# A change to a kernel

A Trainium2 kernel in Tile for eight cores. Each change is traced through the code before it is run; then its result is given, and at the end why.

## The inputs

From the reference program:

~~~python
D_MODEL = 1024
BATCH = 1
SEQ = 1024
DEPTH = 2
N_A = DEPTH // 2
N_B = DEPTH - N_A
HEAD_DIM = 64
MIX_WIDTH = D_MODEL
MEM_LEN = 256
MEM_HEADS = 4
MEM_WIDTH = MEM_HEADS * HEAD_DIM
MAIN_WIDTH = MIX_WIDTH - MEM_WIDTH
POOL_WINDOWS = (2, 4, 8, 16)
POOL_GROUPS = len(POOL_WINDOWS)
POOL_GROUP_DIM = MAIN_WIDTH // POOL_GROUPS
SWA_Q_HEADS = MAIN_WIDTH // HEAD_DIM
SWA_KV_HEADS = 4
SWA_GROUP = SWA_Q_HEADS // SWA_KV_HEADS
KV_WIDTH = 2 * SWA_KV_HEADS * HEAD_DIM
MEM_KV_WIDTH = 2 * MEM_WIDTH
WINDOW = 128
BLOCK = 128
D_FF = 4 * D_MODEL
EPS = 1e-6
kernel_name = "yoco_pool_swa_sink_hybrid"
_drawn_inputs = setup_float32
def setup_float32(seed: int = 0) -> dict:
    key = jax.random.key(0)
    ks = jax.random.split(key, 20)
    f32 = jnp.float32
    def nrm(k, shape, scale):
        return jax.random.normal(k, shape, f32) * scale
    def gain(k, shape):
        return 1.0 + 0.02 * jax.random.normal(k, shape, f32)
    return {
        "x": nrm(ks[0], (BATCH, SEQ, D_MODEL), 1.0),
        "mem": nrm(ks[1], (BATCH, MEM_LEN, D_MODEL), 1.0),
        "norm_mix": gain(ks[2], (DEPTH, D_MODEL)),
        "w_in": nrm(ks[3], (DEPTH, D_MODEL, MIX_WIDTH), D_MODEL ** -0.5),
        "pool_w": nrm(ks[4], (N_A, POOL_GROUPS, POOL_GROUP_DIM, POOL_GROUP_DIM), POOL_GROUP_DIM ** -0.5),
        "pool_scale": gain(ks[5], (N_A, MAIN_WIDTH)),
        "kv_norm": gain(ks[6], (D_MODEL,)),
        "w_kv": nrm(ks[7], (D_MODEL, KV_WIDTH), D_MODEL ** -0.5),
        "k_norm": gain(ks[8], (HEAD_DIM,)),
        "q_norm": gain(ks[9], (N_B, HEAD_DIM)),
        "sinks": nrm(ks[10], (N_B, SWA_Q_HEADS), 0.5),
        "mem_norm": gain(ks[11], (DEPTH, D_MODEL)),
        "w_mem_kv": nrm(ks[12], (DEPTH, D_MODEL, MEM_KV_WIDTH), D_MODEL ** -0.5),
        "mem_q_norm": gain(ks[13], (DEPTH, HEAD_DIM)),
        "mem_k_norm": gain(ks[14], (DEPTH, HEAD_DIM)),
        "w_out": nrm(ks[15], (DEPTH, MIX_WIDTH, D_MODEL), MIX_WIDTH ** -0.5),
        "norm_mlp": gain(ks[16], (DEPTH, D_MODEL)),
        "w_up": nrm(ks[17], (DEPTH, D_MODEL, D_FF), D_MODEL ** -0.5),
        "w_down": nrm(ks[18], (DEPTH, D_FF, D_MODEL), D_FF ** -0.5),
    }
def setup_float32(seed=0):
    import zlib
    import numpy as np
    out = dict(_drawn_inputs(seed))
    spreads = {}
    factors = {'norm_mix': 3.985,
     'pool_scale': 4.198,
     'kv_norm': 8.0,
     'k_norm': 8.0,
     'q_norm': 8.0,
     'sinks': 200.0,
     'mem_norm': 8.0,
     'mem_q_norm': 8.0,
     'mem_k_norm': 8.0,
     'norm_mlp': 2.696}
    for name, (base, spread) in spreads.items():
        noise = np.random.default_rng([zlib.crc32(name.encode()), seed]).standard_normal(out[name].shape)
        drawn = base * np.exp(spread * noise) if base else spread * noise
        out[name] = __import__('jax').numpy.asarray(drawn.astype(out[name].dtype))
    for name, factor in factors.items():
        out[name] = (out[name] * factor).astype(out[name].dtype)
    return out
def setup_inputs():
    return {k: jnp.asarray(v).astype(jnp.bfloat16) for k, v in setup_float32(0).items()}
~~~

## The kernel

This version passes the check below. Parts that the changes do not touch are left out, as marked.

~~~python
from contextlib import ExitStack
from concourse import bass, mybir
from concourse.libnrt import PhysicalAddress
from concourse.replica_groups import get_dma_mask_from_physical, logical_to_physical_core_id
F32 = mybir.dt.float32
F16 = mybir.dt.float16
BF = mybir.dt.bfloat16
ACT = mybir.ActivationFunctionType
OP = mybir.AluOpType
AX = mybir.AxisListType
EPS = 1e-6
NEG = -1.0e30
def input_shard_spec():
    return {
        "w_up": (None, None, "hbm"),
        "w_down": (None, "hbm", None),
        "pool_w": (None, "hbm", None, None),
        "pool_scale": (None, "hbm"),
        "sinks": (None, "hbm"),
    }
def kernel(tc, ins, outs):
    with ExitStack() as es:
        _body(tc, ins, outs, es)
def _body(tc, ins, outs, es):
# ... lines 25 to 32 left out
    def mm_ps(name):
        tag = {"q_ps": "kq", "mk_ps": "kq", "kv_ps": "kq", "s_ps": "mm", "o_ps": "mm", "st_ps": "mm", "ms_ps": "mm",
               "v_ps": "mm", "mv_ps": "mm"}.get(name, "z")
        return ps.tile([128, 512], F32, name=name, tag=tag, bufs=2)
    def tr_ps(name):
        return ps.tile([128, 8, 128], F16, name=name, tag="tr", bufs=2)
# ... lines 39 to 41 left out
    recvs = {(k, b, n): per.tile([128, 512], F16, name=f"rc_{k}{b}{n}") for k in "od" for b in (1, 0) for n in (0, 1)}
    kvo = [per.tile([128, 512], F16, name=f"kvo{b}") for b in range(2)]
    kvr = [per.tile([128, 512], F16, name=f"kvr{b}") for b in range(2)]
    gat = [per.tile([128, 3, 1024], BF, name=f"gat{b}") for b in range(2)]
    NX = 22
    slot = [0]
    wi = [wts.tile([128, 8, 384], BF, name="wi0", tag="wi"), None]
    wq = [wts.tile([128, 8, 128], BF, name="wq0", tag="wq"), None]
    wmk = [wts.tile([128, 8, 2, 128], BF, name="wmk0", tag="wmk0"), wts.tile([128, 8, 2, 128], BF, name="wmk1")]
    wo = [wts.tile([128, 4, 1024], BF, name="wo0", tag="wo"), None]
    wb = wts.tile([128, 4, 384], BF, name="wb")
    grow = cst.tile([32, 128], BF, name="grow")
    grow2 = cst.tile([70, 128], BF, name="grow2")
    G_MIX, G_MEM = (0, 8), (16, 24)
    G_MLP, G_KV, G_PS, G_MQ, G_MK, G_Q, G_K = (32, 40), 48, 56, 96, 98, 100, 101
    act.dma_start(out=grow[0:16, :], in_=ins["norm_mix"][:, :].rearrange("l (c p) -> (l c) p", p=128))
    act.dma_start(out=grow[16:32, :], in_=ins["mem_norm"][:, :].rearrange("l (c p) -> (l c) p", p=128))
    xs = [per.tile([128, 1024], BF, name=f"x{b}", tag=f"xk{b}") for b in range(2)]
    xh = per.tile([32, 1024], BF, name="xh", tag="fin0")
    mem_sb = [per.tile([128, 1024], BF, name=f"mem{c}", tag=f"sb{c}") for c in range(2)]
# ... lines 62 to 68 left out
    ids = cst.tile([128, 8], F32, name="ids")
    gp.iota(ids[:], [[1, 8]], base=0, channel_multiplier=0, allow_small_or_imprecise_dtypes=True)
    par = cst.tile([128, 4, 2], F32, name="par")
    gp.iota(par[:], [[0, 4], [1, 2]], base=0, channel_multiplier=0, allow_small_or_imprecise_dtypes=True)
    idc = cst.tile([128, 2], F32, name="idc")
    eps = cst.tile([128, 1], F32, name="eps")
    gp.memset(eps[:], EPS)
    ident = cst.tile([128, 128], F16, name="ident")
# ... lines 77 to 79 left out
    identb = cst.tile([128, 128], BF, name="identb")
# ... lines 81 to 83 left out
    iot = cst.tile([128, 128], F32, name="iot")
    gp.iota(iot[:], [[1, 128]], base=0, channel_multiplier=-1, allow_small_or_imprecise_dtypes=True)
    tok1 = cst.tile([128, 16], F32, name="tok1")
# ... lines 87 to 95 left out
    sink_raw = cst.tile([128, 6], BF, name="sink_raw")
# ... lines 97 to 102 left out
    def after(d, ins, why):
        tc.add_manual_dep(d.ins, ins.ins.name,
                          mybir.DependencyInfo(mybir.DependencyClass.Sync, mybir.DependencyReason.DATA), reason=why)
    def load(out_, in_):
        depth = ahead[0]
        d = sp.dma_start(out=out_, in_=in_)
        inflight.append(d)
        if gate:
            after(d, gate.pop(), "an exchange goes first")
        if len(inflight) > depth:
            after(d, inflight[-1 - depth], "bounded queue ahead of the exchanges")
    def load_wi(l):
        v = ins["w_in"][l].rearrange("(c p) n -> p c n", p=128)
        if l == 0:
            load(wq[0][:], v[:, :, bass.ds(t_ * 128 + 768, 128)])
            load(wi[l][:], v[:, :, bass.ds(t_ * 384, 384)])
        else:
            wi[1] = wts.tile([128, 8, 384], BF, name="wi1", tag="wi")
            wq[1] = wts.tile([128, 8, 128], BF, name="wq1", tag="wq")
            for i in range(3):
                for a in range(2):
                    load(wi[1][:, :, 128 * i + 64 * a:128 * i + 64 * a + 64], v[:, :, bass.ds(t_ * 384 + 192 * a + 64 * i, 64)])
            load(wq[1][:], v[:, :, bass.ds(t_ * 128 + 768, 128)])
    def load_pair_cols(dst, src):
        v = src.rearrange("(c p) n -> p c n", p=128)
        for a in range(2):
            load(dst[:, :, a, :], v[:, :, bass.ds(t_ * 128 + 256 * a, 128)])
    def load_wo(l):
        v = ins["w_out"][l]
        if l == 1:
            wo[1] = wts.tile([128, 4, 1024], BF, name="wo1", tag="wo")
        if l == 0:
            load(wo[l][:, 0:3, :], v[bass.ds(t_ * 384, 384), :].rearrange("(c p) n -> p c n", p=128))
        else:
            for a in range(2):
                load(wo[l][64 * a:64 * a + 64, 0:3, :], v[bass.ds(t_ * 384 + 192 * a, 192), :].rearrange("(c p) n -> p c n", p=64))
        load(wo[l][:, 3, :], v[bass.ds(t_ * 128 + 768, 128), :])
    wu = [[None] * 8, [None] * 8]
    wd = [[None] * 8, [None] * 8]
    def load_up(l, rng=range(8)):
        v = ins["w_up"][l].rearrange("(c p) n -> p c n", p=128)
        for i in rng:
            wu[l][i] = wts.tile([128, 8, 256], BF, name=f"wu{l}_{i}", tag=f"wu{i}")
            load(wu[l][i][:], v[:, :, 256 * i:256 * i + 256])
    def load_down(l):
        v = ins["w_down"][l].rearrange("(i c p) (a n) -> a i p c n", p=128, c=4, a=2)
        for i in range(8):
            wd[l][i] = wts.tile([128, 4, 512], BF, name=f"wd{l}_{i}", tag=f"wd{i}")
            load(wd[l][i][:], v[i // 4, i % 4])
# ... lines 152 to 162 left out
    def xchg(dst, src, step, exp_ns=1500):
        i = slot[0]
        slot[0] += 1
        for arm in tc.SwitchCoreId([mybir.EngineType.Pool], n=128):
            L = arm.logical
# ... lines 168 to 176 left out
    def kv_send(b):
        i = slot[0]
        slot[0] += 1
        for arm in tc.SwitchCoreId([mybir.EngineType.Pool], n=128):
            L = arm.logical
# ... lines 182 to 193 left out
    def gather(b, n, src):
        i = slot[0]
        slot[0] += 1
        for arm in tc.SwitchCoreId([mybir.EngineType.Pool], n=128):
            L = arm.logical
            base, r = L - L % 8, L % 8
            tgt = logical_to_physical_core_id(base)
            pa = PhysicalAddress.from_phys(tgt)
            if r >= 2 and r % 2 == n:
                hs = slice(512 * n, 512 * n + 512)
                coll[0].remote_dma(gat[b][:, r // 2 - 1, hs], src[:, hs], remote_sem=coll[0].sems[i], pid=pa.pnc,
                                   routing_id=pa.rid, dma_engine_mask=get_dma_mask_from_physical(arm.pa.phys, tgt))
            if r == 0:
                tot = sum(get_dma_mask_from_physical(logical_to_physical_core_id(base + q), tgt).bit_count()
                          for q in range(2 + n, 8, 2))
                coll[0].wait_inc(coll[0].sems[i], tot, acquire=[gat[b][:, :, 512 * n:512 * n + 512]], expected_ns=2000)
    gc1 = cst.tile([128, 32], F32, name="gc1")
    gc2 = cst.tile([128, 70], F32, name="gc2")
    kg = cst.tile([128, 3], F32, name="kg")
    def gain_tables():
        dve.tensor_copy(out=grow2[64:70, 64:128], in_=grow2[64:70, 0:64])
        gt2_ps = ps.tile([128, 128], BF, name="gt2_ps", tag="tr", bufs=2)
        pe.transpose(gt2_ps[:, 0:70], grow2[:], identb[0:70, 0:70])
        dve.tensor_copy(out=gc2[:], in_=gt2_ps[:, 0:70])
        dve.scalar_tensor_tensor(out=kg[:, 0:2], in0=gcol(G_MQ, 2), scalar=0.125, in1=gcol(G_MK, 2),
                                 op0=OP.mult, op1=OP.mult)
        dve.scalar_tensor_tensor(out=kg[:, 2:3], in0=gcol(G_Q, 1), scalar=0.125, in1=gcol(G_K, 1),
                                 op0=OP.mult, op1=OP.mult)
    def gcol(base, cnt):
        return gc1[:, base:base + cnt] if base < 32 else gc2[:, base - 32:base - 32 + cnt]
    def gb(base, n=128, cnt=8):
        return gcol(base, cnt).unsqueeze(2).to_broadcast([128, cnt, n])
    def small(name, n=1):
        return wk.tile([128, n], F32, name=name, tag=name, bufs=4)
    uid = [0]
    def keep(n=1):
        uid[0] += 1
        return cst.tile([128, n], F32, name=f"k{uid[0]}")
    class Stats:
        def __init__(self, n=128):
            self.n, self.ss, self.t = n, keep(2), {}
        def half(self, src, i):
            n = self.n
            junk = wk.tile([128, 512], BF, name="junk", tag="junk", bufs=1)
            act.activation(out=junk[0:n, :], in_=src[:, 512 * i:512 * i + 512], func=ACT.Square, scale=1.0 / 32,
                           accum_out=self.ss[0:n, i:i + 1])
        def full(self, src):
            n = self.n
            junk = wk.tile([128, 1024], BF, name="junkf", tag="part", bufs=2)
            act.activation(out=junk[0:n, :], in_=src[:], func=ACT.Square, scale=1.0 / 32, accum_out=self.ss[0:n, 0:1])
        def close(self, whole=False):
            n = self.n
            ms, ln = self.t["ms"], self.t["ln"] = keep(), keep()
            if whole:
                self.t["ms"] = ms = self.ss[:, 0:1]
            else:
                dve.tensor_tensor(out=ms[0:n, :], in0=self.ss[0:n, 0:1], in1=self.ss[0:n, 1:2], op=OP.add)
            act.activation(out=ln[0:n, :], in_=ms[0:n, :], func=ACT.Ln, bias=eps[0:n, :])
        def need(self, *keys):
            n, ln = self.n, self.t["ln"]
            for key in keys:
# ... lines 255 to 261 left out
                elif key == "dg":
                    et = small("et")
                    dve.tensor_scalar(out=et[:], in0=self.t["ms"][:], scalar1=EPS, scalar2=EPS, op0=OP.add, op1=OP.mult)
                    t = self.t[key] = wk.tile([128, 128], BF, name="dg", tag="dg", bufs=6)
                    dve.tensor_scalar(out=t[:], in0=ident[:], scalar1=et[:], scalar2=None, op0=OP.mult)
        def __getitem__(self, key):
            return self.t[key][0:self.n, :]
    class Transposer:
        def __init__(self, src, n, idn):
            self.src, self.n, self.idn, self.tp = src, n, idn, [None, None]
        def pe(self, hf):
            n = self.n
            tp = self.tp[hf] = ps.tile([128, 4, 128], self.src.dtype, name="tp", tag="tr", bufs=2)
            for c in range(4):
                k = 4 * hf + c
                pe.transpose(tp[:, c, 0:n], self.src[0:n, 128 * k:128 * k + 128], self.idn[0:n, 0:n])
        def evac(self, hf, dst, g0):
            dve.tensor_tensor(out=dst[:, 4 * hf:4 * hf + 4, :], in0=self.tp[hf][:, :, 0:self.n],
                              in1=gb(g0 + 4 * hf, self.n, 4), op=OP.mult)
    def proj_T(dst_ps, wfn, xT, tsl):
        for c in range(8):
            pe.matmul(dst_ps, wfn(c), xT[:, c, tsl], start=(c == 0), stop=(c == 7))
    class KeyNorm:
        def __init__(self, kps, sts, col, dst):
            self.kps, self.sts, self.col, self.dst, self.n = kps, sts, col, dst, 128 * len(sts)
        def square(self):
            self.sq = wk.tile([128, 256], BF, name="ksq", tag="ksq")
            act.activation(out=self.sq[:, 0:self.n], in_=self.kps, func=ACT.Square)
        def mean(self):
            self.mp = mm_ps("ms_ps")
            for i, st in enumerate(self.sts):
                sl = slice(128 * i, 128 * i + 128)
                pe.matmul(self.mp[:, sl], bdo[:], self.sq[:, sl], start=True, stop=False)
                pe.matmul(self.mp[:, sl], onesb[:], st.t["dg"][:], start=False, stop=True)
        def rsqrt(self):
            n = self.n
            self.rk = wk.tile([128, 256], F32, name="rk", tag="rk")
            act.activation(out=self.rk[:, 0:n], in_=self.mp[:, 0:n], func=ACT.Ln)
            act.activation(out=self.rk[:, 0:n], in_=self.rk[:, 0:n], func=ACT.Exp, scale=-0.5)
        def apply(self):
            for a in range(2):
                pr = slice(64 * a, 64 * a + 64)
                dve.scalar_tensor_tensor(out=self.dst[pr, a, :], in0=self.kps[pr], scalar=kg[pr, self.col:self.col + 1],
                                         in1=self.rk[pr, 0:self.n], op0=OP.mult, op1=OP.mult)
    def halves(ap):
        return ap.rearrange("p (x y) -> p x y", y=64)[:, ::3, :]
    class Queries:
        def __init__(self, nt, st):
            self.nt, self.st, self.qps = nt, st, mm_ps("q_ps" if nt > 1 else "q0_ps")
        def proj(self, i, wfn, xT):
            proj_T(self.qps[:, 128 * i:128 * i + 128], wfn, xT, slice(0, 128))
        def square(self):
            n = 128 * self.nt
            self.sq = wk.tile([128, 512], BF, name="qsq", tag="qsq")
            act.activation(out=self.sq[:, 0:n], in_=self.qps[:, 0:n], func=ACT.Square)
        def mean(self):
            n = 128 * self.nt
            self.sp = mm_ps("st_ps")
            pe.matmul(self.sp[:, 0:n], bdo[:], self.sq[:, 0:n], start=True, stop=False)
            pe.matmul(self.sp[:, 0:n], onesb[:], self.st.t["dg"][:].unsqueeze(1).to_broadcast([128, self.nt, 128]),
                      start=False, stop=True)
        def rsqrt(self):
            n = 128 * self.nt
            self.rq = wk.tile([128, 512], F32, name="rq", tag="zr")
            act.activation(out=self.rq[:, 0:n], in_=self.sp[:, 0:n], func=ACT.Ln)
            act.activation(out=self.rq[:, 0:n], in_=self.rq[:, 0:n], func=ACT.Exp, scale=-0.5)
        def apply(self):
            n = 128 * self.nt
            self.qT = wk.tile([128, 512], F16, name="qT", tag="qT", bufs=3)
            dve.tensor_tensor(out=self.qT[:, 0:n], in0=self.qps[:, 0:n], in1=self.rq[:, 0:n], op=OP.mult)
    class Unit:
        def finish_p(self, other=None):
            dve.reciprocal(out=self.sm[:], in_=self.sm[:])
            for a, eng in ((1, other or dve), (0, dve)):
                eng.tensor_scalar(out=self.e[:, a, 0:256], in0=self.e[:, a, 0:256], scalar1=self.sm[:, a:a + 1],
                                  scalar2=None, op0=OP.mult)
        def turn(self):
            self.tp = ps.tile([128, 4, 128], F16, name="ptp", tag="tr", bufs=2)
            for a in range(2):
                for c in range(2):
                    pe.transpose(self.tp[:, 2 * a + c, :], self.e[:, a, 128 * c:128 * c + 128], ident[:])
        def turn_evac(self):
            self.pT = wk.tile([128, 4, 128], F16, name="pT", tag="pT", bufs=3)
            act.copy(out=self.pT[:], in_=self.tp[:])
        def pv(self):
            self.o = mm_ps("o_ps")
            for k in range(4):
                a, c = k // 2, k % 2
                pe.matmul(self.o[:, 0:128], self.values(c, a), self.pT[:, k, :], start=(k == 0), stop=(k == 3))
        def out(self):
            dve.tensor_copy(out=self.dst, in_=self.o[:, 0:128])
    class MemUnit(Unit):
        def __init__(self, l, q, tile_, dst):
            self.l, self.q, self.t, self.dst = l, q, tile_, dst
        def values(self, c, a):
            return mvp[self.l][:, c, 128 * a:128 * a + 128]
        def scores(self):
            self.s = mm_ps("s_ps")
            pe.matmul(self.s[:], self.q.qT[:, 128 * self.t:128 * self.t + 128],
                      mkp[self.l][:].rearrange("p a m -> p (a m)"), start=True, stop=True)
        def logits(self):
            self.s3 = self.s[:].rearrange("p (a m) -> p a m", a=2)
            self.nb = small("mnb", 2)
            dve.tensor_reduce(out=self.nb[:], in_=self.s3, axis=AX.X, op=OP.max, negate=True)
        def exps(self):
            self.e = wk.tile([128, 2, 260], F16, name="se", tag="se", bufs=3)
            self.sm = small("ssm", 2)
            for a in range(2):
                act.activation(out=self.e[:, a, 0:256], in_=self.s3[:, a, :], func=ACT.Exp, bias=self.nb[:, a:a + 1],
                               accum_out=self.sm[:, a:a + 1])
    sbt = [per.tile([128, 2, 260], F32, name=f"sbt{i}", tag=f"sb{i}") for i in range(3)]
    class SwaUnit(Unit):
        def __init__(self, b, i, q, dst):
            self.b, self.i, self.q, self.dst = b, i, q, dst
        def values(self, c, a):
            return (kvr, kvo)[c][self.b][:, 256 + 128 * a:384 + 128 * a]
        def scores(self):
            self.s = mm_ps("s_ps")
            b, qT = self.b, self.q.qT[:, 128 * self.i:128 * self.i + 128]
            pe.matmul(self.s[:, 256:512], qT, kvo[b][:, 0:256], start=True, stop=True)
            pe.matmul(self.s[:, 0:256], qT, kvr[b][:, 0:256], start=True, stop=(b == 0))
            if b == 1:
                pe.matmul(self.s[:, 0:256], onesb[0:1, :], fmr[:].unsqueeze(1).to_broadcast([1, 2, 128]),
                          start=False, stop=True)
        def logits(self):
            s4 = self.s[:].rearrange("p (k a m) -> p a k m", k=2, a=2)
            sb = sbt[self.i]
            self.ng = small("sng", 2)
            for a in range(2):
                dve.tensor_tensor_reduce(out=sb[:, a, 0:256].rearrange("p (k m) -> p k m", k=2), in0=s4[:, a],
                                         in1=bias[:, 2 * self.i + a], scale=-1.0,
                                         scalar=nsink[:, 3 * a + self.i:3 * a + self.i + 1],
                                         op0=OP.add, op1=OP.min, accum_out=self.ng[:, a:a + 1])
        def exps(self):
            sb = sbt[self.i]
            self.e = wk.tile([128, 2, 260], F16, name="se", tag="se", bufs=3)
            self.sm = small("ssm", 2)
            for a in range(2):
                act.activation(out=self.e[:, a, 0:257], in_=sb[:, a, 0:257], func=ACT.Exp, scale=-1.0,
                               bias=self.ng[:, a:a + 1], accum_out=self.sm[:, a:a + 1])
    h = [per.tile([128, 1024], F32, name=f"h{b}") for b in range(2)]
    h16 = [per.tile([128, 1024], F16, name=f"hh{b}") for b in range(2)]
    zT = [per.tile([128, 16, 128], BF, name=f"zT{b}", tag=f"z{b}") for b in range(2)]
    xT_ = [per.tile([128, 8, 128], F16, name=f"xTa{b}") for b in range(2)]
    xK_ = [per.tile([128, 8, 128], F16, name=f"xTk{b}", tag=f"xk{b}") for b in range(2)]
    aT_ = [per.tile([128, 4, 128], F16, name=f"aT{b}") for b in range(2)]
    HS = (slice(0, 512), slice(512, 1024))
    sent, read = {}, {}
    def partial_steps(b, nk, lfn, rfn, key, base, exp_ns, scale=None, per_step=2, late=None):
        part = wk.tile([128, 1024], F16, name="part", tag="part")
        p = [None, None]
        def mms(n, k0):
# ... lines 414 to 417 left out
            if k0 + per_step >= nk:
# ... lines 419 to 428 left out
                else:
                    late.append(add)
        return [lambda n=n, k0=k0: mms(n, k0) for n in range(2) for k0 in range(0, nk, per_step)]
    def sum16(b, key, n):
        dve.tensor_tensor(out=h16[b][:, HS[n]], in0=h[b][:, HS[n]], in1=recvs[key, b, n][:], op=OP.add)
    def sum32(b, key, n):
        if key == "d":
            read[b, n] = gp.tensor_tensor(out=h[b][:, HS[n]], in0=h[b][:, HS[n]], in1=recvs[key, b, n][:], op=OP.add)
            return
        gp.tensor_tensor(out=h[b][:, HS[n]], in0=h[b][:, HS[n]], in1=recvs[key, b, n][:], op=OP.add)
    def out_steps(l, b, base, per_step=2, late=None):
        return partial_steps(b, 4, lambda k: aT_[b][:, k, :], lambda k, n: wo[l][:, k, 512 * n:512 * n + 512], "o", base,
                             (3000, 1500)[l], per_step=per_step, late=late)
# ... lines 442 to 444 left out
        def turn(n):
            tr.pe(n)
            tr.evac(n, xT_[b], G_MLP[l])
            st.half(h16[b], n)
        def last():
            for n in range(2):
                sum32(b, "o", n)
            st.close()
            st.need("rs2")
            mst[b] = st
        return [lambda: sum16(b, "o", 0), lambda: turn(0), lambda: sum16(b, "o", 1), lambda: turn(1), last]
    def up_steps(l, b):
        z = [None]
        def step(i, m):
            if m == 0:
                z[0] = mm_ps("z_ps")
            for c in range(8):
                pe.matmul(z[0][:, 128 * m:128 * m + 128], wu[l][2 * i + m // 2][:, c, 128 * (m % 2):128 * (m % 2) + 128],
                          xT_[b][:, c, :], start=(c == 0), stop=(c == 7))
            if m == 3:
                zr = wk.tile([128, 512], F32, name="zr", tag="zr")
                act.activation(out=zr[:], in_=z[0][:], func=ACT.Relu)
                dve.tensor_tensor(out=zT[b][:, 4 * i:4 * i + 4, :].rearrange("p m t -> p (m t)"),
                                  in0=zr[:], in1=z[0][:], op=OP.mult)
        return [lambda i=i, m=m: step(i, m) for i in range(4) for m in range(4)]
    def down_steps(l, b, late=None):
        return partial_steps(b, 16, lambda k: zT[b][:, k, :],
                             lambda k, n: wd[l][4 * n + k // 4][:, k % 4, :], "d", h[b], (2500, 1500)[l],
                             scale=lambda: mst[b]["rs2"], late=late)
    def run(steps):
        for f in steps:
            f()
    def weave(main, fills):
        for i, f in enumerate(main):
            f()
            run(fills.get(i, []))
    hones = cst.tile([128, 2], BF, name="hones")
# ... lines 482 to 484 left out
    bdo = cst.tile([128, 128], BF, name="bdo")
# ... lines 486 to 488 left out
    onesb = cst.tile([128, 128], BF, name="onesb")
    gp.memset(onesb[:], 1.0)
    mkp = [per.tile([128, 2, 256], F16, name=f"mkp{l}") for l in range(2)]
    mvp = [per.tile([128, 2, 256], F16, name=f"mvp{l}") for l in range(2)]
    for z in (mkp[0], mvp[0]):
        gp.memset(z[:], 0.0)
    memT = [per.tile([128, 8, 256], F16, name=f"memT{l}", tag=f"mT{l}") for l in range(2)]
# ... lines 496 to 498 left out
    xhT = per.tile([128, 8, 32], F16, name="xhT")
    u = [per.tile([128, 384], F16, name=f"u{b}") for b in range(2)]
    uh = per.tile([32, 384], F16, name="uh")
    q0 = {}
    nsink = cst.tile([128, 6], F32, name="nsink")
    bias = cst.tile([128, 6, 2, 128], F32, name="bias")
    def mem_T(l, c):
        tr = Transposer(mem_sb[c], 128, identb)
        for hf in range(2):
            tr.pe(hf)
            tr.evac(hf, memT[l][:, :, 128 * c:128 * c + 128], G_MEM[l])
    def mem_kv_steps(l):
        kn = [None]
        def k():
            kp = mm_ps("mk_ps")
            proj_T(kp[:, 0:256], lambda c: wmk[l][:, c, 0, :], memT[l], slice(0, 256))
            kn[0] = KeyNorm(kp[:, 0:256], mem_st, l, mkp[l])
            kn[0].square()
        def v(mc):
            vp = mm_ps("mv_ps")
            for c in range(8):
                pe.matmul(vp[:, 0:128], memT[l][:, c, 128 * mc:128 * mc + 128], wmk[l][:, c, 1, :],
                          start=(c == 0), stop=(c == 7))
            act.activation(out=halves(mvp[l][:, mc, :]), in_=vp[:, 0:128].rearrange("p (a y) -> p a y", a=2),
                           func=ACT.Copy, scale=mem_st[mc]["rs"])
        def r():
            kn[0].mean()
            kn[0].rsqrt()
        return [k, lambda: v(0), r, lambda: v(1), lambda: kn[0].apply()]
    def x_T(src, n, st, dst):
        tr = Transposer(src, n, identb)
        for hf in range(2):
            tr.pe(hf)
            tr.evac(hf, dst, G_MIX[0])
    def in_proj0(dst, xT, n, st):
        up = mm_ps("u_ps")
        for c in range(8):
            pe.matmul(up[0:n, 0:384], xT[:, c, :], wi[0][:, c, :], start=(c == 0), stop=(c == 7))
        act.activation(out=dst[:], in_=up[0:n, 0:384], func=ACT.Copy, scale=st["rs"])
    dT_, mx_ = {}, {}
    def pool_d(b):
        d = mm_ps("d_ps")
        own, prev = ((pow1, ppr1), (pow0, ppr0))[b]
        spec = ((0, 0, 0, 1), (128, 1, 0, 2), (384, 2, 1, 1))
        for col, ck, j0, nj in spec:
            dst = d[:, col:col + 128 * nj]
            pe.matmul(dst, u[b][:, 128 * ck:128 * ck + 128],
                      own[:, j0:j0 + nj, :].rearrange("p j t -> p (j t)"), start=True, stop=False)
            pe.matmul(dst, uh[:, 128 * ck:128 * ck + 128],
                      prev[:, j0:j0 + nj, :].rearrange("p j t -> p (j t)"), start=False, stop=True)
        dT_[b] = wk.tile([128, 4, 128], F16, name="dT", tag="pT", bufs=3)
        act.copy(out=dT_[b][:].rearrange("p s t -> p (s t)"), in_=d[:])
    def pool_mx(b):
        mx, dT = mm_ps("mx_ps"), dT_[b]
        for oc, ks in enumerate(((0, 1), (0, 1, 2, 3), (2, 3))):
            for i, k in enumerate(ks):
                pe.matmul(mx[:, 128 * oc:128 * oc + 128], wb[:, k, 128 * oc:128 * oc + 128], dT[:, k, :],
                          start=(i == 0), stop=(i == len(ks) - 1))
        dve.tensor_tensor(out=aT_[b][:, 0:3, :], in0=mx[:, 0:384].rearrange("p (c t) -> p c t", c=3),
                          in1=gb(G_PS, 128, 3), op=OP.mult)
    def build_bias():
        btmp = wk.tile([128, 512], F32, name="btmp", tag="zr")
# ... lines 561 to 573 left out
    idf = cst.tile([128, 1], F32, name="idf")
    tf = cst.tile([128, 1], F32, name="tf")
    ng0 = cst.tile([128, 1], F32, name="ng0")
    fm = cst.tile([128, 1], F32, name="fm")
    sfac = cst.tile([128, 1], F32, name="sfac")
    wj = cst.tile([128, 2], F32, name="wj")
    wm = cst.tile([128, 4], F32, name="wm")
    rwj = cst.tile([128, 2], F32, name="rwj")
    rz = cst.tile([128, 2], F32, name="rz")
    tmp2 = cst.tile([128, 48], F32, name="tmp2")
    band_t = wk.tile([128, 256], F32, name="band_t", tag="zr")
    dio = iot[:]
    iot2 = wk.tile([128, 128], F32, name="iot2", tag="zr")
    bands = (band_t[:, 0:128], band_t[:, 128:256])
    fz = cst.tile([128, 1], F32, name="fz")
    cnt = tmp2[:, 0:32].rearrange("p (j t) -> p j t", j=2)
    pow1 = cst.tile([128, 2, 128], F16, name="pow1")
    pow0 = cst.tile([128, 2, 128], F16, name="pow0")
    ppr1 = cst.tile([32, 2, 128], F16, name="ppr1")
    ppr0 = cst.tile([32, 2, 128], F16, name="ppr0")
    fmr = cst.tile([1, 128], BF, name="fmr")
# ... lines 595 to 620 left out
    def band_consts():
        for j in range(2):
            dve.scalar_tensor_tensor(out=bands[j], in0=dio, scalar=wj[:, j:j + 1], in1=ge0[:], op0=OP.is_lt, op1=OP.mult)
            dve.scalar_tensor_tensor(out=pow1[:, j, :], in0=bands[j], scalar=rwj[:, j:j + 1], in1=ident[:],
                                     op0=OP.mult, op1=OP.subtract)
    def band_edge():
        dve.reciprocal(out=cnt, in_=cnt)
        dve.tensor_copy(out=pow0[:, :, 16:128], in_=pow1[:, :, 16:128])
        for j in range(2):
            dve.tensor_tensor(out=cnt[:, j], in0=cnt[:, j], in1=bands[j][:, 0:16], op=OP.mult)
            dve.tensor_tensor(out=pow0[:, j, 0:16], in0=cnt[:, j], in1=ident[:, 0:16], op=OP.subtract)
    for z in (*gat, mkp[1], mvp[1], *kvr, *kvo):
        gp.memset(z[:], 0.0)
    coll.append(es.enter_context(tc.collective(
        replica_groups=[list(range(8))], shared_outs=[*[r[:] for r in recvs.values()], *[q[:] for q in kvr], *[q[:] for q in gat]],
        sems=NX)))
    es.enter_context(tc.manual_schedule(engines={mybir.EngineType.PE, mybir.EngineType.DVE, mybir.EngineType.Activation}))
    gt_ps = ps.tile([128, 128], BF, name="gt_ps", tag="tr", bufs=2)
    pe.transpose(gt_ps[:, 0:32], grow[:], identb[0:32, 0:32])
    dve.tensor_copy(out=gc1[:], in_=gt_ps[:, 0:32])
    for c in range(2):
        mem_T(0, c)
        x_T(xs[1 - c], 128, xst[1 - c], xT_[1 - c])
    for c in range(2):
        mem_st[c].full(mem_sb[c])
        mem_st[c].close(True)
        mem_st[c].need("rs", "dg")
        xst[1 - c].full(xs[1 - c])
        xst[1 - c].close(True)
        xst[1 - c].need("rs", "dg")
    x_T(xh, 32, sth, xhT)
    sth.full(xh)
    sth.close(True)
    sth.need("rs")
    mk = mem_kv_steps(0)
    mk[0]()
    band_consts()
    for b in (1, 0):
        q0[b] = Queries(1, xst[b])
        q0[b].proj(0, lambda c: wq[0][:, c, :], xT_[b])
        q0[b].square()
    mk[2]()
    gain_tables()
    mk[4]()
    for b in (1, 0):
        q0[b].mean()
        q0[b].rsqrt()
        q0[b].apply()
    m0 = {b: MemUnit(0, q0[b], 0, aT_[b][:, 3, :]) for b in (1, 0)}
    mk[1]()
    mk[3]()
    in_proj0(u[1], xT_[1], 128, xst[1])
    in_proj0(uh, xhT, 32, sth)
    m0[1].scores()
    m0[0].scores()
    m0[1].logits()
    m0[1].exps()
    band_edge()
    m0[0].logits()
    in_proj0(u[0], xT_[0], 128, xst[0])
    m0[1].finish_p()
    m0[1].turn()
    m0[1].turn_evac()
    pool_d(1)
    m0[0].exps()
    m0[1].pv()
    m0[1].out()
    pool_mx(1)
    pool_d(0)
    m0[0].finish_p()
    m0[0].turn()
    m0[0].turn_evac()
    adds = []
    op1, op0 = out_steps(0, 1, xs[1], 4, adds), out_steps(0, 0, xs[0], 4, adds)
    op1[0]()
    m0[0].pv()
    m0[0].out()
    pool_mx(0)
    op1[1]()
    run(adds)
    op0[0]()
    gate.extend([sent["o", 1, 1]] * 2)
    load_up(0, range(4, 8))
    load_down(0)
    op0[1]()
    wkv = wts.tile([128, 8, 2, 128], BF, name="wkv", tag="wmk0")
    ahead[0] = 4
    load_pair_cols(wkv, ins["w_kv"])
    load_wi(1)
    load_pair_cols(wmk[1], ins["w_mem_kv"][1])
    load_wo(1)
    ahead[0] = 2
    P, V, A, G, D, X = "pe", "dve", "act", "pool", "dma", "net"
    ops = []
    class Op:
        def __init__(self, eng, dur, fn, deps, bufs, rel, lag):
            self.eng, self.dur, self.fn, self.bufs, self.rel, self.lag = eng, dur, fn, bufs, rel, lag
            self.deps = [d for d in deps if d is not None]
            self.end, self.n = None, len(ops)
            for q in bufs:
                q.ops.append(self)
            ops.append(self)
    def op(eng, dur, fn, deps=(), bufs=(), rel=0.0, lag=0.15):
        return Op(eng, dur, fn, deps, bufs, rel, lag)
    class Buf:
        def __init__(self, tag):
            self.tag, self.ops, self.live = tag, [], False
    def schedule(limits, t0):
        tail = {o: 0.0 for o in ops}
        for o in reversed(ops):
            for d in o.deps:
                tail[d] = max(tail[d], tail[o] + o.dur + d.lag)
        free = dict(t0)
        rot = {k: [] for k in limits}
        left, order = list(ops), []
        def start(o):
            t = o.rel
            if o.eng != X:
                t = max(t, free[o.eng])
            for d in o.deps:
                if d.end is None:
                    return None
                t = max(t, d.end + (d.lag if d.eng != o.eng else 0.0))
            for q in o.bufs:
                if not q.live:
                    r = rot[q.tag]
                    if len(r) >= limits[q.tag]:
                        for u in r[-limits[q.tag]].ops:
                            if u.end is None:
                                return None
                            t = max(t, u.end + 0.1)
            return t
        while left:
            cand = [(start(o), o) for o in left]
            cand = [c for c in cand if c[0] is not None]
            assert cand, [(o.eng, o.n) for o in left][:20]
            best = {}
            for t, o in cand:
                k = o.eng if o.eng != X else o.n
                best[k] = min(best.get(k, 1e9), t)
            e = min(best, key=lambda k: best[k])
            t, o = max((c for c in cand if (c[1].eng if c[1].eng != X else c[1].n) == e and c[0] <= best[e] + 0.05),
                       key=lambda c: tail[c[1]])
            for q in o.bufs:
                if not q.live:
                    q.live = True
                    rot[q.tag].append(q)
            o.t, o.end = t, t + o.dur
            if o.eng != X:
                free[o.eng] = o.end
            left.remove(o)
            order.append(o)
        for o in sorted(order, key=lambda o: (o.t, o.n)):
            if o.fn:
                o.fn()
        return max(o.end for o in ops)
    NET = 2.6
    def exchange(ev, send, wait=NET):
        s = op(G, 0.5, send, [ev])
        return s, op(X, wait, None, [s], lag=0.1)
    class Row:
        pass
    rows_ = {}
    W = {}
    def partial(l, b, key, nk, per, lfn, rfn, mdeps, scale, base, h_prev, arrive):
        part, pb = [None], Buf("part")
        res = []
        for n in range(2):
            pt, tb, prev = [None], Buf("z"), None
            for k0 in range(0, nk, per):
                def mm(n=n, k0=k0, pt=pt):
                    if k0 == 0:
                        pt[0] = mm_ps("po")
                    for k in range(k0, k0 + per):
                        pe.matmul(pt[0][:], lfn(k), rfn(k, n), start=(k == 0), stop=(k == nk - 1))
                prev = op(P, 0.263 * per, mm, [prev, *mdeps(k0, n)], [tb])
            hs = HS[n]
            def evac(n=n, pt=pt, hs=hs):
                if part[0] is None:
                    part[0] = wk.tile([128, 1024], F16, name="part", tag="part")
                sent[key, b, n] = act.activation(out=part[0][:, hs], in_=pt[0][:], func=ACT.Copy,
                                                 scale=1.0 if scale is None else mst[b]["rs2"])
                if key == "o" and (b, n) in read:
                    after(sent[key, b, n], read[b, n], "the peer may write the receive buffer again")
            def addr(n=n, hs=hs):
                dve.tensor_tensor(out=h[b][:, hs], in0=base[:, hs], in1=part[0][:, hs], op=OP.add)
            sc = [scale] if scale is not None else []
            ev = op(A, 0.57, evac, [prev, *sc, h_prev[n]] if key == "o" else [prev, *sc], [tb, pb])
            snd, rcv = exchange(ev, lambda n=n, hs=hs: xchg(recvs[key, b, n][:], part[0][:, hs], lambda r: r ^ 1, 1500))
            pb.ops.append(snd)
            ad = op(V, 0.62, addr, [ev, h_prev[n]], [pb])
            res.append((rcv, ad))
        return res
    def mlp_in(l, b, got):
        st, tr = Stats(), Transposer(h16[b], 128, ident)
        xts, sqs, hs_ = [], [], []
        for n in range(2):
            rcv, ad = got[n]
            s16 = op(V, 0.62, lambda n=n: sum16(b, "o", n), [rcv, ad])
            tb = Buf("tr")
            tp = op(P, 0.27, lambda n=n: tr.pe(n), [s16], [tb])
            xts.append(op(V, 0.62, lambda n=n: tr.evac(n, xT_[b], G_MLP[l]), [tp], [tb]))
            sqs.append(op(A, 0.62, lambda n=n: st.half(h16[b], n), [s16]))
            hs_.append(op(G, 1.12, lambda n=n: sum32(b, "o", n), [s16]))
        def close():
            st.close()
            st.need("rs2")
            mst[b] = st
        return xts, op(A, 0.6, close, sqs), hs_
    def up(l, b, xts):
        mult, last = [], [None] * 8
        for i in range(4):
            z, zb, rb, zr, prev = [None], Buf("z"), Buf("zr"), [None], None
            for m in range(4):
                def mm(i=i, m=m, z=z):
                    if m == 0:
                        z[0] = mm_ps("z_ps")
                    for c in range(8):
                        pe.matmul(z[0][:, 128 * m:128 * m + 128],
                                  wu[l][2 * i + m // 2][:, c, 128 * (m % 2):128 * (m % 2) + 128],
                                  xT_[b][:, c, :], start=(c == 0), stop=(c == 7))
                prev = last[2 * i + m // 2] = op(P, 0.53, mm, [prev, *xts, W["u", l, 2 * i + m // 2]], [zb])
            def relu(z=z, zr=zr):
                zr[0] = wk.tile([128, 512], F32, name="zr", tag="zr")
                act.activation(out=zr[0][:], in_=z[0][:], func=ACT.Relu)
            def mul(i=i, z=z, zr=zr):
                dve.tensor_tensor(out=zT[b][:, 4 * i:4 * i + 4, :].rearrange("p m t -> p (m t)"),
                                  in0=zr[0][:], in1=z[0][:], op=OP.mult)
            r = op(A, 0.5, relu, [prev], [zb, rb])
            mult.append(op(V, 0.62, mul, [r], [zb, rb]))
        return mult, last
    def down(l, b, mult, rs2, h_prev):
        used = {}
        def mdeps(k0, n):
            return [mult[k0 // 4], W["d", l, 4 * n + k0 // 4]]
        n0 = len(ops)
        res = partial(l, b, "d", 16, 2, lambda k: zT[b][:, k, :], lambda k, n: wd[l][4 * n + k // 4][:, k % 4, :],
                      mdeps, rs2, h[b], h_prev, None)
        mms = [o for o in ops[n0:] if o.eng == P]
        return res, [mms[8 * n + 2 * q + 1] for n in range(2) for q in range(4)]
    def at(t):
        return op(X, 0.0, None, rel=t, lag=0.0)
    def load_ops(key, l, uses):
        vu = ins["w_up"][l].rearrange("(c p) n -> p c n", p=128)
        vd = ins["w_down"][l].rearrange("(i c p) (a n) -> a i p c n", p=128, c=4, a=2)
        for i in range(8):
            def go(i=i):
                if key == "u":
                    wu[l][i] = wts.tile([128, 8, 256], BF, name=f"wu{l}_{i}", tag=f"wu{i}")
                    load(wu[l][i][:], vu[:, :, 256 * i:256 * i + 256])
                else:
                    wd[l][i] = wts.tile([128, 4, 512], BF, name=f"wd{l}_{i}", tag=f"wd{i}")
                    load(wd[l][i][:], vd[i // 4, i % 4])
            W[key, l, i] = op(D, 1.8, go, [uses[i]], lag=1.6)
    T0 = 41.0
    for i in range(8):
# ... lines 877 to 879 left out
    def late_consts():
        dve.tensor_scalar(out=nsink[:], in0=sink_raw[:], scalar1=-1.0, scalar2=None, op0=OP.mult)
        for i in range(3):
            dve.tensor_copy(out=sbt[i][:, :, 256], in_=nsink[:].rearrange("p (a i) -> p i a", a=2)[:, i])
# ... lines 884 to 889 left out
    for c in range(2):
        trm = Transposer(mem_sb[c], 128, identb)
        for hf in range(2):
            tb = Buf("tr")
            tp = op(P, 0.27, lambda trm=trm, hf=hf: trm.pe(hf), (), [tb])
            mts.append(op(V, 0.62, lambda trm=trm, hf=hf, c=c: trm.evac(hf, memT[1][:, :, 128 * c:128 * c + 128], G_MEM[1]),
                          [tp], [tb]))
    lc = op(V, 0.5, late_consts, mts)
    bb, bst = Buf("zr"), {}
    def bias_prep():
        bst["t"] = wk.tile([128, 512], F32, name="btmp", tag="zr")
        dist = bst["t"][:, 0:256].rearrange("p (k m) -> p k m", k=2)
        gp.iota(dist, [[-128, 2], [-1, 128]], base=128, channel_multiplier=1, allow_small_or_imprecise_dtypes=True)
    def bias_mask():
        dist = bst["t"][:, 0:256].rearrange("p (k m) -> p k m", k=2)
        mask = bst["t"][:, 256:512].rearrange("p (k m) -> p k m", k=2)
        m2 = bias[:, 0]
        dve.tensor_scalar(out=mask, in0=dist, scalar1=0.0, scalar2=NEG, op0=OP.is_lt, op1=OP.mult)
        dve.tensor_scalar(out=m2, in0=dist, scalar1=128.0, scalar2=NEG, op0=OP.is_ge, op1=OP.mult)
        dve.tensor_tensor(out=mask, in0=mask, in1=m2, op=OP.add)
        dve.tensor_scalar(out=dist, in0=dist, scalar1=sfac[:], scalar2=None, op0=OP.mult)
    def bias_head(i, a):
        dist = bst["t"][:, 0:256].rearrange("p (k m) -> p k m", k=2)
        mask = bst["t"][:, 256:512].rearrange("p (k m) -> p k m", k=2)
        sl = 2.0 ** (-8.0 * (i + 3 * a + 1) / 12.0)
        dve.scalar_tensor_tensor(out=bias[:, 2 * i + a], in0=dist, scalar=sl, in1=mask, op0=OP.mult, op1=OP.add)
# ... lines 916 to 923 left out
    st1 = [Stats(), Stats()]
    def front(b, got, free_xT, free_xK):
        st, tr, dst, f = st1[b], Transposer(h16[b], 128, ident), kvo[b], {}
        xk, xt, sqs, s32 = [], [], [], []
        for n in range(2):
            s16 = op(V, 0.62, lambda n=n: sum16(b, "d", n), got[n])
            tb = Buf("tr")
            tp = op(P, 0.27, lambda n=n: tr.pe(n), [s16], [tb])
            xk.append(op(V, 0.62, lambda n=n: tr.evac(n, xK_[b], G_KV), [tp], [tb]))
            xt.append(op(V, 0.62, lambda n=n: tr.evac(n, xT_[b], G_MIX[1]), [tp, *free_xT], [tb]))
            sqs.append(op(A, 0.62, lambda n=n: st.half(h16[b], n), [s16]))
            s32.append(op(G, 1.12, lambda n=n: sum32(b, "d", n), [s16]))
        cl = op(A, 0.5, st.close, sqs)
        dg = op(V, 0.3, lambda: st.need("dg"), [cl])
        kb, vb, mb, qb, sb = Buf("kq"), Buf("mm"), Buf("mm"), Buf("kq"), Buf("mm")
        def kproj():
            f["kp"] = mm_ps("kv_ps")
            proj_T(f["kp"][:, 0:128], lambda c: wkv[:, c, 0, :], xK_[b], slice(0, 128))
            f["kn"] = KeyNorm(f["kp"][:, 0:128], [st], 2, dst[:, 0:256].rearrange("p (a t) -> p a t", a=2))
        def vproj():
            f["vp"] = mm_ps("v_ps")
            for c in range(8):
                pe.matmul(f["vp"][:, 0:128], xK_[b][:, c, :], wkv[:, c, 1, :], start=(c == 0), stop=(c == 7))
        def vput():
            st.need("rs")
            act.activation(out=halves(dst[:, 256:512]), in_=f["vp"][:, 0:128].rearrange("p (a y) -> p a y", a=2),
                           func=ACT.Copy, scale=st["rs"])
        def qproj(j):
            if "q" not in f:
                f["q"] = Queries(4, st)
            f["q"].proj(j, (lambda c: wi[1][:, c, 128 * j:128 * j + 128]) if j < 3 else (lambda c: wq[1][:, c, :]), xT_[b])
        k = op(P, 0.53, kproj, [*xk, W["kv"]], [kb])
        ksq = op(A, 0.25, lambda: f["kn"].square(), [k], [kb])
        v = op(P, 0.53, vproj, [*xk, W["kv"]], [vb])
        km = op(P, 0.13, lambda: f["kn"].mean(), [ksq, dg], [mb])
        kr = op(A, 0.6, lambda: f["kn"].rsqrt(), [km], [mb])
        ka = op(V, 0.55, lambda: f["kn"].apply(), [kr], [kb])
        vp = op(A, 0.4, vput, [v, cl], [vb])
        snd, rcv = exchange(ka, lambda: kv_send(b))
        snd.deps.append(vp)
        qp = None
        for j in (3, 0, 1, 2):
            qp = op(P, 0.53, lambda j=j: qproj(j), [*xt, W["i"], qp], [qb])
        qs = op(A, 0.5, lambda: f["q"].square(), [qp], [qb])
        qm = op(P, 0.53, lambda: f["q"].mean(), [qs, dg], [sb])
        zb = Buf("zr")
        qr = op(A, 1.2, lambda: f["q"].rsqrt(), [qm], [sb, zb])
        qa = op(V, 0.62, lambda: f["q"].apply(), [qr], [qb, zb])
        return f, qp, ka, vp, rcv, qa, s32
    mk = {}
    def mem_k():
        kp = mm_ps("mk_ps")
        proj_T(kp[:, 0:256], lambda c: wmk[1][:, c, 0, :], memT[1], slice(0, 256))
        mk["kn"] = KeyNorm(kp[:, 0:256], mem_st, 1, mkp[1])
    def mem_v(mc):
        vp = mk[mc] = mm_ps("mv_ps")
        for c in range(8):
            pe.matmul(vp[:, 0:128], memT[1][:, c, 128 * mc:128 * mc + 128], wmk[1][:, c, 1, :], start=(c == 0), stop=(c == 7))
    def mem_vput(mc):
        act.activation(out=halves(mvp[1][:, mc, :]), in_=mk[mc][:, 0:128].rearrange("p (a y) -> p a y", a=2),
                       func=ACT.Copy, scale=mem_st[mc]["rs"])
    kb, mb = Buf("kq"), Buf("mm")
    k = op(P, 1.05, mem_k, [*mts, W["mk"]], [kb])
    k = op(A, 0.36, lambda: mk["kn"].square(), [k], [kb])
    k = op(P, 0.27, lambda: mk["kn"].mean(), [k], [mb])
    k = op(A, 0.7, lambda: mk["kn"].rsqrt(), [k], [mb])
    mka = op(V, 0.8, lambda: mk["kn"].apply(), [k], [kb])
    mva = []
    for mc in range(2):
        vb = Buf("mm")
        v = op(P, 0.53, lambda mc=mc: mem_v(mc), [*mts, W["mk"]], [vb])
        mva.append(op(A, 0.3, lambda mc=mc: mem_vput(mc), [v], [vb]))
    def unit(w, f, qa, kdeps, vdeps):
        sb, eb, tb, pb, ob = Buf("mm"), Buf("se"), Buf("tr"), Buf("pT"), Buf("mm")
        swa = isinstance(w, SwaUnit)
        def scores():
            w.q = f["q"]
            w.scores()
        s = op(P, 0.55 if swa else 0.27, scores, [qa, *kdeps], [sb])
        lg = op(V, 0.85 if swa else 0.62, w.logits, [s, lc, *bh], [sb])
        ex = op(A, 1.0, w.exps, [lg], [eb] if swa else [sb, eb])
        fi = op(V, 0.62, w.finish_p, [ex], [eb])
        tu = op(P, 0.27, w.turn, [fi], [eb, tb])
        te = op(A, 0.5, w.turn_evac, [tu], [tb, pb])
        pv = op(P, 0.27, w.pv, [te, *vdeps], [pb, ob])
        return op(V, 0.22, w.out, [pv], [ob])
    FT = {}
    def attention(b, got, free_xT):
        f, qp, ka, vp, rcv, qa, s32 = front(b, got, free_xT, ())
        FT[b] = (f, ka, vp, rcv, qa)
        outs_ = [unit(MemUnit(1, None, 3, aT_[b][:, 3, :]), f, qa, [mka], mva)]
        for i in range(3):
            outs_.append(unit(SwaUnit(b, i, None, aT_[b][:, i, :]), f, qa, [ka, rcv], [vp, rcv]))
        got_o = partial(1, b, "o", 4, 2, lambda k: aT_[b][:, k, :], lambda k, n: wo[1][:, k, 512 * n:512 * n + 512],
                        lambda k0, n: [*outs_, wo_in], None, h[b], s32, None)
        xts, rs, hp = mlp_in(1, b, got_o)
        for o in xts:
            o.deps.append(qp)
        return xts, rs, hp
    fin = [per.tile([128, 1024], BF, name=f"fin{b}", tag=f"mT{b}") for b in range(2)]
    def finish(b, got):
        for n in range(2):
            def go(n=n):
                dve.tensor_tensor(out=fin[b][:, HS[n]], in0=h[b][:, HS[n]], in1=recvs["d", b, n][:], op=OP.add)
                gather(b, n, fin[b])
                if n == 1:
                    store(b)
            op(V, 0.62, go, got[n])
    def store(b):
        r0 = 512 * (1 - b)
        sp.dma_start(out=out[0, r0:r0 + 128, :], in_=fin[b][:])
        sp.dma_start(out=out[0, r0 + 128:r0 + 512, :].rearrange("(g p) d -> p g d", p=128), in_=gat[b][:])
    y1, rt1, hq1 = attention(1, d1, [ul1[7]])
    y0, rt0, hq0 = attention(0, d0, [ul0[7]])
    mv1, _ = up(1, 1, y1)
    e1, _ = down(1, 1, mv1, rt1, hq1)
    finish(1, e1)
    mv0, _ = up(1, 0, y0)
    e0, _ = down(1, 0, mv0, rt0, hq0)
    finish(0, e0)
    end = schedule({"z": 2, "kq": 2, "mm": 2, "tr": 2, "zr": 2, "se": 3, "pT": 3, "part": 2}, {e: T0 for e in (P, V, A, G, D)})
    if True:
        print("SCHED end", end)
        for o in sorted(ops, key=lambda o: o.t):
            if o.eng == P:
                print("%.2f %.2f %d %s" % (o.t, o.end, o.n, o.fn.__qualname__.split(".")[-1]))
~~~

## The check

Each version is built for the chip and then run in the instruction-level simulator with its race detector on. The run must end, and the outputs must be finite and agree with the reference within bounds. A version can fail by a data race, a semaphore race, a deadlock, NaN or inf, wrong values, a read of memory that it has not written, or a refusal by the build. The simulator fills memory that was never written with NaN and refuses most reads of bytes that still belong to an earlier tile. Tile gives a tile its slot at its first write; tiles of one tag take their slots in the order in which the code first writes them, while other ready work may be reordered; a deadlock over slots is found when the kernel is built. The race detector takes semaphore waits and drains, with what follows from them, as order. Queue order serves between TensorE's matmuls and transposes, except in the row-tile case below; on another engine it does not order a compute instruction's write after an earlier compute instruction's read, whatever the distance. It also counts as data races, when nothing orders them, two engines on one PSUM bank and 32-partition quadrant, reads included; two matmuls from different row tiles of one tiling mode into one bank and quadrant; and two Pool instructions in which different Q7 cores both read or both write the same 16 partitions, the cores being counted from each operand's start partition. A wait on an engine's compute instruction covers its earlier compute instructions. Most reads of SBUF or PSUM bytes last written under another tensor's name are refused, padding included.

## Change 1, to the kernel above

~~~diff
--- before.py
+++ after.py
@@ -716,7 +716,7 @@
         def __init__(self, eng, dur, fn, deps, bufs, rel, lag):
             self.eng, self.dur, self.fn, self.bufs, self.rel, self.lag = eng, dur, fn, bufs, rel, lag
             self.deps = [d for d in deps if d is not None]
-            self.end, self.n = None, len(ops)
+            self.end, self.n, self.soft = None, len(ops), []
             for q in bufs:
                 q.ops.append(self)
             ops.append(self)
@@ -728,7 +728,7 @@
     def schedule(limits, t0):
         tail = {o: 0.0 for o in ops}
         for o in reversed(ops):
-            for d in o.deps:
+            for d in o.deps + o.soft:
                 tail[d] = max(tail[d], tail[o] + o.dur + d.lag)
         free = dict(t0)
         rot = {k: [] for k in limits}
@@ -1022,13 +1022,14 @@
         return xts, rs, hp
     fin = [per.tile([128, 1024], BF, name=f"fin{b}", tag=f"mT{b}") for b in range(2)]
     def finish(b, got):
+        prev = None
         for n in range(2):
             def go(n=n):
                 dve.tensor_tensor(out=fin[b][:, HS[n]], in0=h[b][:, HS[n]], in1=recvs["d", b, n][:], op=OP.add)
                 gather(b, n, fin[b])
                 if n == 1:
                     store(b)
-            op(V, 0.62, go, got[n])
+            prev = op(V, 0.62, go, [*got[n], prev])
     def store(b):
         r0 = 512 * (1 - b)
         sp.dma_start(out=out[0, r0:r0 + 128, :], in_=fin[b][:])
@@ -1038,7 +1039,10 @@
     mv1, _ = up(1, 1, y1)
     e1, _ = down(1, 1, mv1, rt1, hq1)
     finish(1, e1)
+    after_a = [o for o in ops if o.eng == P][-1]
+    n0 = len(ops)
     mv0, _ = up(1, 0, y0)
+    ops[n0].soft.append(after_a)
     e0, _ = down(1, 0, mv0, rt0, hq0)
     finish(0, e0)
     end = schedule({"z": 2, "kq": 2, "mm": 2, "tr": 2, "zr": 2, "se": 3, "pT": 3, "part": 2}, {e: T0 for e in (P, V, A, G, D)})
~~~

### Trace

1. Hunks. (a) `Op` gains `self.soft = []`. (b) The tail loop walks `o.deps + o.soft`. (c) In `finish`, the n=1 op gains the n=0 op as a dependency through `prev`; this concerns `fin[b]`, `gat[b]`, two gather semaphores and the store. (d) `after_a` names the last P op made before row 0's layer-1 `up`, and `ops[n0].soft.append(after_a)` links to it. No tile, tag, shape, bank, semaphore count or new engine instruction is added; what can change is emission order.

2. Hunks a and b: can the soft edge corrupt the tails? `reversed(ops)` visits `ops[n0]` before `after_a`, since `after_a` was made earlier. By then `tail[ops[n0]]` is complete, because its users have higher numbers. `tail[after_a]` becomes at least `tail[ops[n0]] + 0.53 + 0.15`, and the rise passes to row 1's ancestors. `start` still reads only `o.deps`, so the edge is a priority and never a wait.

3. Hunk d: which ops are these? After `finish(1, e1)`, which adds V ops only, the last P op is the matmul step of `down(1,1)` with n=1, k0=14. The first op made by `up(1, 0, y0)` is `mm` with i=0, m=0, an Op on P, so `ops[n0]` exists. `after_a.lag` is 0.15. Nothing is undefined.

4. Hunk c: for n=0 `[*got[0], None]` is filtered by `if d is not None`. For n=1 the dependency is the V op of n=0. Emission is thus add 0, gather 0, add 1, gather 1, `store(b)`. The store reads both halves of `fin[b]`, and both are now certainly written before it in code. `fin[b]` reuses tag `mT{b}`; are `memT` readers emitted earlier? `mem_k` and `mem_v` lead to `mka, mva`, on which each row's memory unit and so `finish` depends. This closes for layer 1; layer 0's reads are emitted before the scheduler.

5. Can the greedy scheduler get stuck at `assert cand`? Tag z, limit 2: first trip, `mm` i=0 takes a slot, i=1 the second, and i=2 needs `relu` and `mul` of i=0. Those need zr, whose holders end in `mul`, `qa` or the bias work. A partial's z ends at `evac`, which needs `part`, freed by `ad` and `snd`; neither needs another z. The last trip is the same. Tag tr: `front`'s `xt` waits for `free_xT`, layer 0's `ul0[7]` or `ul1[7]`, which precede its `got`. Tags mm, kq, se and pT drain toward `pv`, whose `rcv` comes from an X op. No cycle appears.

6. Do tags outside `limits` jam under the new order? `ksq`, `qsq` and `rk` live within a kq holder's span, and `part`, tagged without bufs, is modelled with 2. The default of `wk` is in left-out lines. `ssm` has 4 slots and spans `ex` to `fi`, inside three `se` holders. `dg` has 6 for two memory, two x and two `st1` tiles.

7. Shared storage without an op dependency: `sbt[i]` is written by `logits` of both rows and read by `exps`. Could row 0's `logits(i)` be emitted before row 1's `exps(i)`? The new tails raise row 1's `exps` but leave row 0's chain lower, and row 1's front precedes. The order moves away from the overwrite; exact times cannot be formed because layer-0 ops are partly left out.

8. Receive buffers: does reordering let a peer overwrite `recvs["d", b, n]` early? Layer 1's `evac` for "o" has `h_prev[n]`, the `sum32` op, so `read[b, n]` exists and `after(sent[key, b, n], read[b, n], ...)` holds the send. The peer's layer-1 "d" needs both "o" halves through `xts`. This is closed by dependency on any schedule. `xchg` itself is partly left out.

9. Semaphores: `slot[0]` advances in emission order, identical for all cores, and the number of exchanges is unchanged, so `NX = 22` still fits. Core 0's Pool may wait in `gather(1, 0)` earlier; the matching sends sit at the same emission place elsewhere and need only earlier exchanges. No circular wait follows.

10. Weights: `load_ops` emits layer-1 tiles after `uses[i]`, whose lists are in left-out lines. Favouring row 1 moves its uses earlier, not later. PSUM tiles keep their tags, and data dependencies still fix who writes first.

11. Weighing: the soft edge is priority only, and the `finish` edge tightens order. The riskiest access is `sbt[i]` in row 0's `logits`, with no explicit edge; the larger tail of row 1, from `tail[d] = max(...)`, favours the safe order. The forecast is a pass.

Verdict before the run: it passes the check (chance of passing: 88 in 100).

### Result

The version passed the check.

## Why change 1 passed

A near version read memory that it had not written, or went out of bounds:

~~~text
concourse.bass_interp.WorkerFailure: Worker process crashed during simulation: 1 (exit code 1), 2 (exit code 1), 3 (exit code 1), 6 (exit code 1)
Worker 1 raised RuntimeError: Attempt to read data for sbuf tensor fin1_1733 (id: 166) accessed memory that's potentially conflicting with
- memT1_234 (line 495, id: 72)
(The other workers' errors are in this exception's `raised`, and on stderr.)
~~~

From that version to this one:

~~~diff
--- before.py
+++ after.py
@@ -1023,4 +1023,5 @@
     fin = [per.tile([128, 1024], BF, name=f"fin{b}", tag=f"mT{b}") for b in range(2)]
     def finish(b, got):
+        prev = None
         for n in range(2):
             def go(n=n):
@@ -1029,5 +1030,5 @@
                 if n == 1:
                     store(b)
-            op(V, 0.62, go, got[n])
+            prev = op(V, 0.62, go, [*got[n], prev])
     def store(b):
         r0 = 512 * (1 - b)
~~~

The easiest place to break is `store(b)`, which `go` emits when `n == 1` and which reads all of `fin[b]`. The scheduler emits ops sorted by `(o.t, o.n)`, so the code order of the two halves is computed, not written.

Here `prev = op(V, 0.62, go, [*got[n], prev])` makes the n=1 add depend on the n=0 add. So `start` puts the second after the first. The store is then emitted when both halves have been written, and Tile can order it behind both writes.

The near version used `op(V, 0.62, go, got[n])`. The halves had separate matmul chains and nothing tied them, so n=1 could come first; which time tipped it lies partly in left-out lines. The store then reads half 0 of `fin1` before any write in code. `fin[1]` reuses tag `mT1`, so those bytes are still those of `memT1`, the two names in the message. The message names no instruction, but the only other reader of `fin[b]` in the printed code, `gather`, takes just the half that its own `go` has added before it, so the reader was the store.

In the kernel before the change the edge was missing too; only its computed order protected it. The deciding rule is the check's: most reads of bytes still another tile's are refused, and this store's was.

On a chip. No chip run of this version is shown, and a pass in the simulator leaves that open.

The trace in hindsight. Step 4 decided it: it lists add 0, gather 0, add 1, gather 1, `store(b)` and finds both halves "now certainly written before it".

Step 9 is false in "Core 0's Pool may wait in `gather(1, 0)` earlier". `wait_inc` there only declares a coming count and holds no engine; later accesses of the acquired `gat` half wait for it.

Step 11 ranks `sbt[i]` as "The riskiest access"; the near run broke at `fin1`. Step 7's closing, "The order moves away from the overwrite", was a guess, settled by the pass for this schedule only. Step 10 rested on left-out uses, and its "data dependencies still fix who writes first" is false across the two rows: no dependency orders their `up` or `unit` tiles in one PSUM tag, so the computed emission order decides it. Step 5 errs in "neither needs another z": one `Buf("part")` serves both halves of a partial, so its last `ad` and `snd` come after the second half's z. Its conclusion stands for this schedule, as the pass shows. The other recounted figures agree, among them 22 slots and tail increments of 0.53 and 0.15.

To carry over. When a scheduler's priorities change, check every closure that reads what a sibling op writes, such as a store emitted with the last half: unless a dependency forces the sibling to be emitted first, only the computed order protects it.
